# A change to a kernel

A Trainium2 kernel in raw Bass. Each change is traced through the code before it is run; then its result is given, and at the end why.

## The inputs

From the reference program:

~~~python
D_MODEL = 1024
BATCH = 1
SEQ = 512
DEPTH = 1
CHUNK = 64
LEFT_CHUNKS = 8
BAND = (LEFT_CHUNKS + 1) * CHUNK
ATT_HEADS = 8
ATT_HEAD_DIM = 64
ATT_WIDTH = ATT_HEADS * ATT_HEAD_DIM
MAX_REL = 128
LRU_WIDTH = D_MODEL
LRU_BLOCKS = 16
LRU_BLOCK = LRU_WIDTH // LRU_BLOCKS
CONV_WIDTH = 4
LRU_C = 8.0
D_FF = 2816
N_SUB = 3
EPS = 1e-6
PROJ_SIZES = (ATT_WIDTH, ATT_WIDTH, ATT_WIDTH, LRU_WIDTH, LRU_WIDTH, D_MODEL, D_MODEL)
PROJ_WIDTH = sum(PROJ_SIZES)
DEPTH_2 = 2
GRID_W = 64
CTX_LEN = 256
HEAD_DIM = 64
ROPE_FREQS = HEAD_DIM // 4
ROPE_THETA = 10000.0
Q_BLOCK = 128
ATTN_SCALE = HEAD_DIM ** -0.5
FOURIER_GROUP_DIM = 64
FOURIER_GROUPS = (3 * D_MODEL // 8) // FOURIER_GROUP_DIM
FOURIER_WIDTH = FOURIER_GROUPS * FOURIER_GROUP_DIM
DIFF_HEADS = D_MODEL // 256
DIFF_QK_WIDTH = DIFF_HEADS * 2 * HEAD_DIM
DIFF_V_DIM = 2 * HEAD_DIM
DIFF_V_WIDTH = DIFF_HEADS * DIFF_V_DIM
GQA_Q_HEADS = D_MODEL // 128
GQA_GROUP = 4
GQA_KV_HEADS = GQA_Q_HEADS // GQA_GROUP
N_MOD = 6
def setup_inputs(seed=0):
    out = dict(first_inputs(seed))
    for name, value in second_inputs(seed + 1).items():
        if name != "x":
            out[name + "_2"] = value
    return out
def setup_inputs(seed=0):
    import zlib
    import numpy as np
    out = dict(_drawn_inputs(seed))
    spreads = {}
    factors = {'norm_post': 3.062,
     'conv_b': 3.051,
     'lru_ba': 8.0,
     'lru_bx': 8.0,
     'b_mod_2': 2.752,
     'g_pre_mix_2': 7.346,
     'g_post_mix_2': 7.45,
     'g_pre_mlp_2': 6.726,
     'g_post_mlp_2': 7.8,
     'q_norm_2': 8.0,
     'k_norm_2': 8.0,
     'diff_lambda_2': 3.195,
     'diff_subln_2': 8.0,
     'conv_dw_bias_2': 8.0,
     'conv_ln_g_2': 8.0,
     'conv_ln_b_2': 25.245}
    for name, (base, spread) in spreads.items():
        noise = np.random.default_rng([zlib.crc32(name.encode()), seed]).standard_normal(out[name].shape)
        drawn = base * np.exp(spread * noise) if base else spread * noise
        out[name] = __import__('jax').numpy.asarray(drawn.astype(out[name].dtype))
    for name, factor in factors.items():
        out[name] = (out[name] * factor).astype(out[name].dtype)
    return out
~~~

## The kernel

This version passes the check below. Parts that the changes do not touch are left out, as marked.

~~~python
from contextlib import ExitStack, contextmanager
import math
import numpy as np
import concourse.bass as bass
from concourse import mybir
F32 = mybir.dt.float32
F32R = mybir.dt.float32r
BF16 = mybir.dt.bfloat16
ACT = mybir.ActivationFunctionType
ALU = mybir.AluOpType
AX = mybir.AxisListType
P = 128
D = 1024
KD = D // P
L = 512
LC = 256
TT = L + LC
FF1 = 2816
FF2 = 4096
CW = 256
# ... lines 21 to 26 left out
SCALE = 64 ** -0.5
GELU_C = math.sqrt(2.0 / math.pi)
def tiles_of(w, rows, cols):
    part = w[rows, :][:, cols] if not isinstance(cols, slice) else w[rows, cols]
# ... lines 31 to 43 left out
    return np.concatenate([a, b], axis=2).reshape(P, PANEL)
def feature_rows(w, c):
    return w[:, c:c + CW].T.reshape(2, P, D).transpose(1, 0, 2).reshape(P, PANEL)
def cols_panels(w, c0, c1):
    if c1 - c0 == w.shape[1] and w.shape[1] in (9 * D, 6 * D):
        plain = N_FIRST * CW if w.shape[1] == 9 * D else 0
        return [tiles_of(w, slice(0, D), slice(c, c + CW)) for c in range(0, plain, CW)] + [feature_rows(w, c) for c in range(plain, c1, CW)]
    if w.shape == (D, D) and c1 - c0 == D:
        return [tiles_of(w, slice(r, r + D // 2), slice(c, c + 512)) for c in range(0, D, 512) for r in range(0, D, D // 2)]
    return [full(tiles_of(w, slice(0, D), slice(c, min(c + CW, c1)))) for c in range(c0, c1, CW)]
# ... lines 54 to 57 left out
    up = [[up_gu(wgu, c, 0), up_gu(wgu, c, 1)] for c in range(n)]
# ... lines 59 to 73 left out
PAIRED = np.concatenate([np.arange(64) + 64 * (4 * kv + g) for g in range(4) for kv in range(2)])
def mix2_panels(v, l):
    w = v["w_in_2"][l]
    def merge(gate0, wb):
        out = []
        for j in range(2):
# ... lines 80 to 86 stand in the diff
    ps += cols_panels(w, 1280, 1664) + dft_panels(L) + (dft_panels(LC) if l == 0 else [])
    ps += merge(3456, v["w_br_fourier_2"][l])
    return ps + merge(6528, v["w_br_conv_2"][l]) + cols_panels(v["w_out_2"][l], 0, D)
BAND = np.minimum(2 * P + np.arange(P)[:, None] - np.arange(2 * P)[None, :], 2 * P)
def rope_tables():
# ... lines 92 to 96 left out
    return np.stack([np.tile(cos, (2, 1)), np.tile(sin, (2, 1))], axis=1)
# ... lines 98 to 107 left out
class Counts:
# ... lines 109 to 111 left out
    def sem(self, kind):
        if kind not in self.sems:
            self.sems[kind] = self.ctx.enter_context(self.nc.semaphore("sm_" + kind))
            self.count[kind] = 0
        return self.sems[kind]
    def up(self, kind, key=None, by=1):
        s = self.sem(kind)
        self.count[kind] += by
        if key is not None:
            self.name(kind, key, kind, self.count[kind])
        return s, by
# ... lines 123 to 128 left out
    def at(self, kind, key, plus=0):
        if self.known is None:
            return self.sem(kind), 1
        sem_kind, v = self.known[(kind, key)]
        out = v + plus
        assert not isinstance(out, int) or out > 0, (kind, key, plus)
        return self.sem(sem_kind), out
    @contextmanager
    def loop(self, eng, n):
        before = dict(self.count)
# ... lines 139 to 155 left out
        self.name, self.gated, self.T, self.p0, self.mod0 = name, gated, T, first, mod0
# ... lines 157 to 160 left out
        self.lead, self.half, self.trips = mods
# ... lines 162 to 170 left out
class Rows:
    def __init__(self, tag, T):
        self.tag, self.rows, self.units = tag, [], []
        for t in range(4):
            for half in ((None,) if tag == "d" else (0, 1)):
                for g in range(1 if T <= L else 2):
                    self.units.append((t, half, g))
                    for i in (range(4) if g == 0 else range(4, 6)):
                        js = (0, 1) if half is None else (half,)
                        self.rows.append((len(self.units) - 1, i, js, 0 if g == 0 else L, TT))
        self.steps = [(r, j) for r, row in enumerate(self.rows) for j in row[2]]
# ... lines 182 to 189 left out
    def __getitem__(self, r):
        n, i, js, k0, k1 = self.rows[r]
        return self.units[n], i, js, k0, k1
    def unit(self, n):
        return self.units[n]
    def unit_no(self, r):
        return self.rows[r][0]
    def unit_start(self, r):
        return r == 0 or self.rows[r - 1][0] != self.rows[r][0]
    def unit_end(self, r):
        return r == len(self.rows) - 1 or self.rows[r + 1][0] != self.rows[r][0]
    def slot(self, j):
# ... lines 202 to 207 stand in the diff
    def last_unit_of(self, t):
        return max(n for n, u in enumerate(self.units) if u[0] == t)
    def query_event(self, X, t, g):
        q = "dq" if self.tag == "d" else "gq"
        if g == 1 and self.tag == "d":
            return "ctx_kept", X(q, t)
        return "roped", X(q, t)
def program(nc, ctx, io, C, first, n_panels, stop):
    sem, up, at, known = C.sem, C.up, C.at, C.known
    def sb(name, shape, dt=F32, stack=ctx):
        return stack.enter_context(nc.sbuf_tensor("b_" + name, [P] + shape, dt))
# ... lines 219 to 235 left out
    with arena as s:
# ... lines 237 to 251 left out
        with ExitStack() as s2:
            sb("section", [12448], F32, s2)
            with ExitStack() as s3:
                grow = sb("grow", [2, D], F32, s3)
            with ExitStack() as s3:
# ... lines 257 to 267 stand in the diff
            ga = sb("ga", [2, L], F32, s2)
            gx = sb("gx", [2, L], F32, s2)
            gm = sb("gm", [2, L], F32, s2)
# ... lines 271 to 273 left out
        with ExitStack() as s2:
# ... lines 275 to 278 left out
            qm = sb("qm", [2, L], F32, s2)
# ... lines 280 to 284 left out
            ctxin = sb("ctxin", [KD, LC], F32, s2)
    with ExitStack() as s:
# ... lines 287 to 301 stand in the diff
                    gate_d = sb("gate_d", [4, TT], F32, s4)
                with ExitStack() as s4:
                    vp = sb("vp", [3, TT + 90], F32, s4)
# ... lines 305 to 323 left out
    ps = ctx.enter_context(nc.psum_tensor("ps", [P, 8, 512], F32))
    y = y_whole[:, :].rearrange("p (k t) -> p k t", t=TT)
    yt = y_whole[:, :].rearrange("p (t d) -> p t d", d=D)
    def const(name):
        return cst[:, CST[name]:CST[name] + dict(CST_SIZES)[name]]
    def pcol(name, j, n=1):
        return par[:, PAR[name] + j:PAR[name] + j + n]
    def spans(T):
        return [(0, L), (L, TT)][:1 if T <= L else 2]
    def wide(bank, T):
        return ps[:, bank:bank + len(spans(T)), :].rearrange("p a n -> p (a n)")[:, 0:T]
# ... lines 335 to 343 left out
            "mlp1": Mlp("mlp1", False, TT, first["mlp1"], 56, ((0,), 2, 7)),
            "mlp2": Mlp("mlp2", False, L, first["mlp2"], 84, ((), 0, 7))}
# ... lines 346 to 354 stand in the diff
    head_bank = lambda u, w: (3 * (u % 2) + (1, 2, 1, 0)[w - 1], 3 * P if w == 1 else 0)
    piece = lambda T: L if T <= L else LC
# ... lines 357 to 364 stand in the diff
    NORMS = {
        "n0": (None, (L, 0, 8, ("norm_pre", 0))),
# ... lines 367 to 375 left out
    OUT_BANK = lambda T, half, t: 4 * half + t if T <= L else (6 * half + t) % 8
    group_of = lambda t: 0 if t < L // P else 1
    JUNK_BANK = {"n0": 4, "n4": 4}
    COND_ROWS = {"ffn1": ("n0", 0, 1), "ffn2": ("n2", 1, 3), "mlp1": ("n4", 1, 3)}
# ... lines 380 to 397 left out
    GROUPS = [(0, L), (L, TT)]
# ... lines 399 to 449 left out
        for st in [s for s in ORDER if s in NORMS and NORMS[s][0]]:
# ... lines 451 to 454 left out
    def _(act):
# ... lines 456 to 484 left out
        def norm(st, finish=None):
# ... lines 486 to 501 left out
        def norm_tail(st):
            pre = NORMS[st][1]
            if pre:
# ... lines 505 to 507 left out
                for k in range(KD):
# ... lines 509 to 511 left out
                    bank = turn_banks(st)[k % len(turn_banks(st))][0]
                    whole = (hf[:, k % 3, :], "hf")
                    for dst, kind in ((whole,) if hi_by_vector(T, k) else ((hhi[:, k, :], "h_hi"), whole)):
                        for g, (a, b) in groups(T):
                            act.activation(dst[:, a:b], ps[:, bank + g, 0:b - a], ACT.Identity,
                                           bias=mods[:, pre[1] + k, g:g + 1],
                                           scale=v[:, 2 + g, k:k + 1]).then_inc(*up(kind, (st, k, g)))
# ... lines 519 to 711 left out
        def mix2(st):
# ... lines 713 to 716 left out
            def next_split():
                panel[0] += 1
                split(panel[0])
# ... lines 720 to 723 left out
            def gates(tag, j, between=None):
                for a in range(2):
                    next_split()
                    for n in range(2):
                        t = 2 * a + n
                        act.wait_ge(*at("out", (panel[0] - 1, n)))
                        if (tag, j) != ("d", 0):
                            act.wait_ge(*at("gated", X(*((tag, 0) if j else (BRANCHES[BRANCHES.index(tag) - 1], 1)), t)))
                        if (tag, j, t) == ("g", 0, 0):
                            act.wait_ge(*at("c_lo", X("g", 3)))
                        act.activation(gate_tile(tag)[:, t, 0:T], wide(2 * t % 4, T), ACT.Sigmoid).then_inc(*up("gate", X(tag, j, t)))
# ... lines 735 to 737 left out
            def row_exp(rows, r, j):
                u, i, js, k0, k1 = rows[r]
# ... lines 740 to 745 left out
                act.activation(pr2[:, r % 2, rows.slot(j), 0:k1 - k0], s, ACT.Exp, bias=small[:, c:c + 1],
                               accum_out=small[:, c + 4:c + 5]).then_inc(*up("exp", X(rows.tag, r, j)))
            def keep_output(rows, r):
                uno = rows.unit_no(r)
                t, half, g = rows.unit(uno)
                o = slice(0, P) if half is None else slice(64 * half, 64 * half + 64)
                a, b = GROUPS[g]
# ... lines 753 to 761 stand in the diff
                        row_exp(rows, *steps[0])
                    if r >= 1 and rows.unit_end(r - 1):
                        keep_output(rows, r - 1)
                    u, i, js, k0, k1 = rows[r]
                    act.wait_ge(*at("tr", X(rows.tag, r)))
                    if rows.unit_start(r) and rows.unit_no(r) >= 1:
                        act.wait_ge(*at("pv", X(rows.tag, rows.unit_no(r) - 1)))
                    n = (k1 - k0) // P
                    q0 = (i % 4) * P
                    src = ps[:, 4:6, :].rearrange("p a n -> p (a n)")[:, 0:k1 - k0].rearrange("p (k q) -> p k q", q=P)
# ... lines 772 to 777 stand in the diff
                act.wait_ge(*at("tr", X("d", len(rows) - 1)))
                act.activation(pr2[:, t // 2, t % 2, 0:T], aq[:, t, 0:T], ACT.Square).then_inc(*up("sub_sq", X(t)))
            def sub_root():
                act.wait_ge(*at("sub_sum", X()))
                act.activation(hst[:, 0:4 * T // P], ps[:, 5, 0:4 * T // P], ACT.Sqrt, bias=eps[:, :], scale=1.0 / P)                   .then_inc(*up("sub_root", X()))
            def head_squares(tag, bank, size, out):
                i = head_no(tag)
                if i >= 2:
                    act.wait_ge(*at("hsum", X(HEAD_TAGS[i - 2])))
                act.wait_ge(*at(*out))
                act.activation(pr2[:, i % 2, 0, 0:size], wide(bank, size), ACT.Square).then_inc(*up("hsq", X(tag)))
            def head_root(tag, size):
                i = head_no(tag)
                if i >= 2:
                    act.wait_ge(*at("hrows", X(HEAD_TAGS[i - 2])))
                act.wait_ge(*at("hsum", X(tag)))
                m = 2 * size // P
                act.activation(hst[:, HST(tag):HST(tag) + m], ps[:, 5, 0:m], ACT.Sqrt, bias=eps[:, :], scale=1.0 / 64)                   .then_inc(*up("hroot", X(tag)))
            def keep_rows(tag, size):
                i = head_no(tag)
                if i >= 1:
                    act.wait_ge(*at("hnormed", X(HEAD_TAGS[i - 1])))
# ... lines 800 to 813 left out
            for a in range(2):
                next_split()
                for n in range(2 if T > L else 0):
                    act.wait_ge(*at("roped", X("dq", 2 * a + n)))
                    act.activation(aq[:, 2 * a + n, L:TT], ps[:, 2 * (2 * a + n) % 4 + 1, 0:LC], ACT.Copy)\
                       .then_inc(*up("ctx_kept", X("dq", 2 * a + n)))
            for a in range(2):
                next_split()
                for t in range(6):
                    act.wait_ge(*at("out", (panel[0] - 1, t)))
                    act.activation(dv[:, t, a * CW:(a + 1) * CW], ps[:, DV_BANK[t], 0:CW], ACT.Copy).then_inc(*up("dv", X(a, t)))
# ... lines 825 to 828 left out
            def normed_hi(t):
                act.wait_ge(*at("subbed", X(t)))
                act.activation(ch[:, t, 0:T], aq[:, t, 0:T], ACT.Copy).then_inc(*up("c_hi", X("d", t)))
# ... lines 832 to 837 left out
            gates("d", 0, between_gates)
            gates("d", 1)
# ... lines 840 to 865 stand in the diff
            keep_hi("g", 4, ch, lambda k: aq[:, k, 0:T])
            for n in range(3):
                next_split()
# ... lines 869 to 874 left out
            for a in range(2):
                next_split()
                for n in range(2 - a):
# ... lines 878 to 881 left out
                    act.activation(uf_tile[t][:, 0:T], wide(2 * t % 4, T), ACT.Copy).then_inc(*up("uf", X(t)))
# ... lines 883 to 902 left out
            for n in range(3):
                act.wait_ge(*at("cnormed", X(n)))
                act.activation(cvs[:, n, 0:T], cvs[:, n, 0:T], ACT.Silu, bias=pcol("ln_b", 3 * l + n),
                               scale=pcol("ln_g", 3 * l + n)).then_inc(*up("ready", X("c", n)))
# ... lines 907 to 921 left out
        for n, st in enumerate(ORDER):
# ... lines 923 to 932 left out
    def _(dve):
# ... lines 934 to 968 left out
        def prepare(st):
            post, pre = NORMS[st]
            v = vec[:, int(st[1]) % 2, :, :]
            for t0, t1, n in MOD_NEED.get(st, ()):
# ... lines 973 to 977 left out
                for c in range(1 if t0 < 72 else 2):
                    src = ps[:, 7, 2 * t0 + c:2 * t1 + c:2] if st == "n0" else mods[:, t0:t1, c]
# ... lines 980 to 990 left out
        def norm_stats(st, finish=None):
# ... lines 992 to 1104 left out
        def mix1():
# ... lines 1106 to 1157 left out
                dve.tensor_copy(qm[o:o + 64, u % 2, :], qf[o:o + 64, u // 2, :]).then_inc(*up("qm", u))
# ... lines 1159 to 1185 left out
            def keep(u):
                o, t = 64 * (u % 2), u // 2
                dve.wait_ge(*at("pv", u))
                src = ps[o:o + 64, 6 + u % 2, :].rearrange("p (a n) -> p a n", a=2)
                hi, lo = hhi[o:o + 64, 2 * t:2 * t + 2, L:TT], hlo[o:o + 64, 2 * t:2 * t + 2, L:TT]
# ... lines 1191 to 1226 left out
        def mix2(st):
# ... lines 1228 to 1231 left out
            def turn(tag, t, src, dst, scratch, rope_event):
                dve.wait_ge(*at(rope_event, st))
                chain(dve.stream_shuffle(scratch, src, swap))
                chain(dve.tensor_tensor(scratch, scratch, rope[:, 1, :], ALU.mult))
                chain(dve.tensor_tensor(dst, src, rope[:, 0, :], ALU.mult))
                dve.tensor_tensor(dst, dst, scratch, ALU.add).then_inc(*up("roped", X(tag, t)))
            def head_reciprocal(tag, size):
                dve.wait_ge(*at("hroot", X(tag)))
                s = hst[:, HST(tag):HST(tag) + 2 * size // P]
                dve.reciprocal(s, s).then_inc(*up("hrec", X(tag)))
# ... lines 1242 to 1262 left out
            def masked_query(rows, r, j):
                uno = rows.unit_no(r)
                t, half, g = rows.unit(uno)
# ... lines 1266 to 1271 left out
                dve.tensor_scalar(qm2[o, j, 0:b - a], aq[o, t, a:b], SCALE, None, ALU.mult).then_inc(*up("qm", X(rows.tag, uno, j)))
            def row_max(rows, r, j):
                u, i, js, k0, k1 = rows[r]
                c = ROW_COL(r, j)
                dve.wait_ge(*at("scores", X(rows.tag, r, j)))
                if r >= 2:
                    dve.wait_ge(*at("exp", X(rows.tag, r - 2, rows[r - 2][2][-1])))
# ... lines 1279 to 1281 left out
            def row_probs(rows, r):
                u, i, js, k0, k1 = rows[r]
                n = k1 - k0
                c = ROW_COL(r, js[0]) + 4
                dve.wait_ge(*at("exp", X(rows.tag, r, js[-1])))
                chain(dve.reciprocal(small[:, c:c + len(js)], small[:, c:c + len(js)]))
                if len(js) == 2:
                    chain(dve.tensor_scalar(pr2[:, r % 2, 1, 0:n], pr2[:, r % 2, 1, 0:n], small[:, c + 1:c + 2],
                                            small[:, 48:49], ALU.mult, ALU.mult))
                    dve.scalar_tensor_tensor(pr2[:, r % 2, 0, 0:n], pr2[:, r % 2, 0, 0:n], small[:, c:c + 1],
                                             pr2[:, r % 2, 1, 0:n], ALU.mult, ALU.add).then_inc(*up("probs", X(rows.tag, r)))
# ... lines 1293 to 1298 stand in the diff
                    chain(dve.memset(qm2[o:o + 64, half, :], 0.0))
                for r, j in rows.first_steps():
                    if rows.unit_start(r):
                        masked_query(rows, r, j)
            def attention(rows):
                for step in rows.first_steps():
# ... lines 1305 to 1313 stand in the diff
            dve.wait_ge(*at("lv", st))
            v = pr2[:, 0, 0, 0:256].rearrange("p (a b d) -> p a b d", a=2, b=2)
# ... lines 1316 to 1327 left out
            for t in range(4):
                dve.wait_ge(*at("roped", X("dq", t)))
# ... lines 1330 to 1333 left out
            for a in range(2):
                for t in (2 * a, 2 * a + 1):
                    dve.wait_ge(*at("sub_rows", X(t)))
                    dve.scalar_tensor_tensor(aq[:, t, 0:T], aq[:, t, 0:T], small[:, 49:50], wide(4 + 2 * (t % 2), T), ALU.mult, ALU.mult)                       .then_inc(*up("subbed", X(t)))
                for t in (2 * a, 2 * a + 1):
                    dve.wait_ge(*at("c_hi", X("d", t)))
                    dve.tensor_tensor(cl[:, t, 0:T], aq[:, t, 0:T], ch[:, t, 0:T].bitcast(F32), ALU.subtract).then_inc(*up("c_lo", X("d", t)))
            merge("d", 0, p0 + 8)
            merge("d", 1, p0 + 8)
# ... lines 1343 to 1363 stand in the diff
                v = padded(n, T)
                ins = dve.tensor_tensor(v[:, :, 15:15 + w], pieces(wide(4 * (n % 2), T), T), v[:, :, 15:15 + w], ALU.mult)
                if T > L:
# ... lines 1367 to 1370 left out
            def tap(i):
                n, t = i // 31, i % 31
                dve.wait_ge(*at(*(("vp", X(n)) if t == 0 else ("tap", X(i - 1)))))
                src, dst = padded(n, T)[:, :, t:t + w], pieces(cvs[:, n, 0:T], T)
# ... lines 1375 to 1414 left out
                C.name("c_lo", X("f", f), *C.labels[("yf_lo", X(groups(T)[-1][0], f))])
# ... lines 1416 to 1444 left out
        for st in ORDER:
# ... lines 1446 to 1457 left out
    def _(pe):
# ... lines 1459 to 1467 left out
        def wtile(p, kt, cw, k, c0, n=P):
# ... lines 1469 to 1485 left out
        def turn_h(st, k):
# ... lines 1487 to 1492 left out
            bank = ring[k % len(ring)][0]
# ... lines 1494 to 1501 left out
        def gate_rows(st, banks, reader=None):
# ... lines 1503 to 1524 left out
        def mlp(m):
# ... lines 1526 to 1572 left out
            def down(c, p, i=None):
                pe.wait_ge(lo_ready, lin(p + 1, m.per_trip, i))
                pe.wait_ge(*at("hid_lo", ("start", st), lin(2 * c + 2, 4, i)))
                for o in range(O):
                    tok, half = slice(o // 2 * P, (o // 2 + 1) * P), o % 2
# ... lines 1578 to 1601 left out
        def claim(banks, event):
            for b in banks:
                if b in free:
                    pe.wait_ge(*at(*free[b]))
                free[b] = event
# ... lines 1607 to 1612 left out
        def project(p, kt, cw, src, T, banks, events, ready=None, whole=True, more=None, amid=None):
            if ready and len(set(banks)) == len(banks):
                pe.wait_ge(hi_ready, p + 1)
                for n, bank in enumerate(banks):
                    claim(range(bank, bank + len(spans(T))), events[n])
                for k in range(kt):
                    pe.wait_ge(*at(*ready(k)))
                    for n, bank in enumerate(banks):
                        for h, (a, b) in enumerate(spans(T)):
                            by_high(ps[:, bank + h, 0:b - a], wtile(p, kt, cw, k, n * P), src(k, a, b), k == 0)
                    if more:
                        more(k)
                pe.wait_ge(lo_ready, p + 1)
                for n, bank in enumerate(banks):
                    for h, (a, b) in enumerate(spans(T)):
                        for k in range(kt):
                            ins = by_low(ps[:, bank + h, 0:b - a], wtile(p, kt, cw, k, n * P), src(k, a, b), k == kt - 1)
                    ended(ins, p, n, whole and n == len(banks) - 1)
                return
            pe.wait_ge(lo_ready, p + 1)
# ... lines 1633 to 1640 stand in the diff
                        hi, lo = src(k, a, b)
# ... lines 1642 to 1648 stand in the diff
        def by_token(p, cw, c0, c1, T, banks, events, n0=0, more=None):
            pe.wait_ge(lo_ready, p + 1)
            for t in range(T // P):
# ... lines 1652 to 1659 left out
        def from_h(k, a, b):
            return hhi[:, k, a:b], hlo[:, k, a:b]
        def out_product(st, T, p, src, ready):
            gate_rows(st, (6, 7, 6, 7), reader=True)
            for half in range(2):
                for rows in range(2):
                    q = p + 2 * half + rows
                    pe.wait_ge(lo_ready, q + 1)
                    for t in TILES(T):
                        bank = OUT_BANK(T, half, t)
# ... lines 1670 to 1680 left out
        def mix1():
# ... lines 1682 to 1704 left out
            def scores(u):
                pe.wait_ge(*at("qm", u))
                pe.wait_ge(*at("k", u // 2))
                for i in SCORE_ORDER:
                    b, c = head_bank(u, i + 1)
                    if i:
                        claim([b], ("biased", (u, i)))
                    ins = pe.matmul(ps[:, b, c:c + (i + 1) * P], qm[:, u % 2, i * P:(i + 1) * P], kf[:, u // 2, 0:(i + 1) * P],
                                    start=True, stop=True)
                    if i != 2:
                        ins.then_inc(*up("scores", (u, i)))
                C.name("scores", (u, 2), *C.labels[("scores", (u, 0))])
            def turn(u):
                pe.wait_ge(*at("probs", (u, 3)))
                for j in TURN_ORDER:
                    b, c = head_bank(u, 4 - j)
                    if j != 3:
                        claim([b], ("pt", (u, 3 if j == 1 else j)))
                    for i in range(j, 4):
                        ins = pe.transpose(ps[:, b, c + (i - j) * P:c + (i - j + 1) * P], pr[:, u % 2, i, j * P:(j + 1) * P], const("ident"))
                    if j != 1:
                        ins.then_inc(*up("tr", (u, j)))
                C.name("tr", (u, 1), *C.labels[("tr", (u, 3))])
# ... lines 1728 to 1768 left out
        def mix2(st):
# ... lines 1770 to 1807 left out
            def head_sum(tag, size):
                pe.wait_ge(*at("hsq", X(tag)))
                claim([5], ("hroot", X(tag)))
                for i in range(size // P):
                    ins = pe.matmul(ps[:, 5, 2 * i:2 * i + 2], pr2[:, head_no(tag) % 2, 0, i * P:(i + 1) * P],
                                    const("block")[:, 0:P:64], start=True, stop=True)
                ins.then_inc(*up("hsum", X(tag)))
            def head_rows(tag, size):
                pe.wait_ge(*at("hrec", X(tag)))
                claim([4, 5] if size > L else [4], ("hkept", X(tag)))
                for i in range(size // P):
                    for m in range(2):
                        c = HST(tag) + 2 * i + m
                        ins = pe.matmul(ps[64 * m:64 * m + 64, 4 + i // 4, (i % 4) * P:(i % 4 + 1) * P],
                                        hst[:, c:c + 1].to_broadcast([P, 64]), const("ident"), start=True, stop=True)
# ... lines 1823 to 1832 stand in the diff
                    pe.wait_ge(*at("qm", X(rows.tag, rows.unit_no(r), j)))
                b = rows.bank(r, j)
                claim([b, b + 1] if k1 - k0 > L else [b], ("exp", X(rows.tag, r, j)))
                q = qm2[:, j, (i % 4) * P:(i % 4 + 1) * P]
                if k0 == 0:
                    pe.matmul(ps[:, b, :], q, keys(u)[:, 0:L], start=True, stop=True)
                    ins = pe.matmul(ps[:, b + 1, 0:LC], q, keys(u)[:, L:TT], start=True, stop=True)
                else:
                    ins = pe.matmul(ps[:, b, 0:LC], q, keys(u)[:, L:TT], start=True, stop=True)
                ins.then_inc(*up("scores", X(rows.tag, r, j)))
            def weigh(rows, r, values):
                u, i, js, k0, k1 = rows[r]
                uno, (a, b), n = rows.unit_no(r), GROUPS[u[2]], (k1 - k0) // P
                pe.wait_ge(*at("pt", X(rows.tag, r)))
                if rows.tag == "g" and uno == 0:
                    pe.wait_ge(*at("gv", X()))
                claim([6 + uno % 2], ("kept", X(rows.tag, uno)))
                for k in range(n):
# ... lines 1851 to 1862 stand in the diff
                    pe.wait_ge(*at("probs", X(rows.tag, r)))
                    claim([4, 5], ("pt", X(rows.tag, r)))
                    for k in range((k1 - k0) // P):
                        ins = pe.transpose(ps[:, 4 + k // 4, (k % 4) * P:(k % 4 + 1) * P],
                                           pr2[:, r % 2, 0, k * P:(k + 1) * P], const("ident"))
                    ins.then_inc(*up("tr", X(rows.tag, r)))
                weigh(rows, len(rows) - 1, values)
# ... lines 1870 to 1873 left out
            for a in range(2):
                kind = "ctx_kept" if T > L else "roped"
                project(p + 2 + a, KD, CW, from_h, T, (0, 2), [(kind, X("dq", 2 * a + n)) for n in range(2)])
            for a in range(2):
                by_token(p + 4 + a, CW, 0, CW, TT, DV_BANK, [("dv", X(a, t)) for t in range(6)])
# ... lines 1879 to 1885 stand in the diff
                        sub_sums()
                    elif t < 3:
                        sub_rows(2 * t - 2)
# ... lines 1889 to 1906 stand in the diff
                project(p, KD, CW, from_h, T, (b, b + 2), [("vp", X(n)), ("sg", X(n))])
                p += 1
# ... lines 1909 to 1986 left out
        for st in ORDER:
# ... lines 1988 to 1997 left out
def lay_out(v):
# ... lines 1999 to 2005 left out
    ps = []
# ... lines 2007 to 2025 left out
    par = {
# ... lines 2027 to 2031 left out
        "q_norm": np.tile(v["q_norm_2"], (1, 2)).T, "k_norm": np.tile(v["k_norm_2"], (1, 2)).T,
        "subln": v["diff_subln_2"].T, "conv_dw": columns(v["conv_dw_2"]), "conv_dw_b": columns(v["conv_dw_bias_2"]),
        "ln_g": columns(v["conv_ln_g_2"]), "ln_b": columns(v["conv_ln_b_2"]),
        "rb_far": np.tile(v["rel_bias"][0][:, -1], (P, 1)),
# ... lines 2036 to 2038 left out
    half = np.kron(np.eye(2), np.ones((64, 64)))
# ... lines 2040 to 2042 left out
    arrays = {
# ... lines 2044 to 2049 left out
        "lv": np.tile(v["diff_lambda_2"].reshape(1, 2, 256), (P, 1, 1)),
# ... lines 2051 to 2069 left out
~~~

## The check

Each version is built for the chip and then run in the instruction-level simulator with its race detector on. The run must end, and the outputs must be finite and agree with the reference within bounds. A version can fail by a data race, a semaphore race, a deadlock, NaN or inf, wrong values, a read of memory that it has not written, or a refusal by the build. The simulator fills memory that was never written with NaN and refuses most reads of bytes that still belong to an earlier tile. The race detector takes semaphore waits and drains, with what follows from them, as order. Queue order serves between TensorE's matmuls and transposes, except in the row-tile case below; on another engine it does not order a compute instruction's write after an earlier compute instruction's read, whatever the distance. It also counts as data races, when nothing orders them, two engines on one PSUM bank and 32-partition quadrant, reads included; two matmuls from different row tiles of one tiling mode into one bank and quadrant; and two Pool instructions in which different Q7 cores both read or both write the same 16 partitions, the cores being counted from each operand's start partition. A wait on an engine's compute instruction covers its earlier compute instructions. Most reads of SBUF or PSUM bytes last written under another tensor's name are refused, padding included.

## Change 1, to the kernel above

~~~diff
--- before.py
+++ after.py
@@ -80,7 +80,7 @@
             out += cols_panels(w, gate0 + 512 * j, gate0 + 512 * (j + 1)) + rows_panels(wb, 512 * j, 512 * (j + 1))
         return out
     ps = cols_panels(w, 0, 512) + cols_panels(w, 1664, 2176) + cols_panels(w, 512, 1024) + merge(4480, v["w_br_diff_2"][l])
-    ps += cols_panels(w[:, 2176:2688][:, PAIRED], 0, 512) + cols_panels(w, 1024, 1280)
+    ps += cols_panels(np.concatenate([w[:, 1024:1152], w[:, 2176:2688][:, PAIRED], w[:, 1152:1280]], axis=1), 0, 3 * CW)
     for n in range(3):
         ps += cols_panels(np.concatenate([w[:, 2688 + n * P:2688 + (n + 1) * P], w[:, 3072 + n * P:3072 + (n + 1) * P]], axis=1), 0, CW)
     ps += merge(5504, v["w_br_gqa_2"][l][PAIRED, :])
@@ -202,6 +202,12 @@
         return j if self.tag == "d" else 0
     def bank(self, r, j):
         return 2 * (j if self.tag == "d" else r % 2)
+    def first_row(self, n):
+        return [row[0] for row in self.rows].index(n)
+    def last_row(self, n):
+        return max(r for r, row in enumerate(self.rows) if row[0] == n)
+    def units_at(self, r, ahead):
+        return [n for n in range(1, len(self.units)) if max(self.first_row(n) - ahead, -1) == r]
     def last_row_with(self, n, j):
         found = [r for r in range(len(self.rows)) if self.rows[r][0] < n and j in self.rows[r][2]]
         return found[-1] if found else None
@@ -257,11 +263,10 @@
                 macc = sb("macc", [4, 2, CW], F32, s3)
             with ExitStack() as s3:
                 crow = sb("crow", [2, D], F32, s3)
-            with ExitStack() as s3:
-                sb("vp_in_use", [1280], F32, s3)
-                rstd = sb("rstd", [TT], F32, s3)
-            with ExitStack() as s3:
-                gk = sb("gk", [1, TT], F32, s3)
+        with ExitStack() as s2:
+            sb("attention", [12288], F32, s2)
+            gk = sb("gk", [1, TT], F32, s2)
+            ks = sb("ks", [2, TT], F32R, s2)
         with ExitStack() as s2:
             xpad = sb("xpad", [2, L + 4], F32, s2)
             xc = sb("xc", [2, L], F32, s2)
@@ -287,15 +292,21 @@
         dk = sb("dk", [4, TT], F32, s)
         dv = sb("dv", [6, 512], F32, s)
         with ExitStack() as s2:
-            qm2 = sb("qm2", [2, L], F32, s2)
+            with ExitStack() as s3:
+                qm2 = sb("qm2", [2, L], F32, s3)
+            qs0 = sb("qs0", [2, L], F32R, s2)
             pr2 = sb("pr2", [2, 2, TT], F32, s2)
             gv = sb("gv", [6, P], F32, s2)
-            rope = sb("rope", [2, L], F32, s2)
+            with ExitStack() as s3:
+                rope = sb("rope", [2, L], F32, s3)
+            qs1 = sb("qs1", [2, L], F32R, s2)
         with ExitStack() as s2:
             ch = sb("ch", [4, TT], F32R, s2)
             cl = sb("cl", [4, TT], F32R, s2)
             with ExitStack() as s3:
                 aq = sb("aq", [4, TT], F32, s3)
+                with ExitStack() as s4:
+                    rstd = sb("rstd", [TT], F32, s4)
                 with ExitStack() as s4:
                     pt2 = sb("pt2", [6, L], F32, s4)
                 with ExitStack() as s4:
@@ -346,9 +357,9 @@
     LAYER, TOKENS = {"mix2": 0, "mix3": 1}, {"mix2": TT, "mix3": L}
     BRANCHES = ("d", "g", "f", "c")
     DFT_PANELS = [(0, 1, 2), (0, 1)]
-    DV_BANK, GK_BANK = [4, 5, 6, 7, 4, 5], 2
-    GV_BANK = {TT: 6, L: 0}
-    GQ_BANK = {TT: [0, 2, 6, 0], L: [0, 1, 6, 7]}
+    DV_BANK = [4, 5, 6, 7, 4, 5]
+    GQ_BANK = {TT: [2, 6, 0, 2], L: [2, 3, 6, 7]}
+    GK_BANK, GV_BANK = 0, {TT: 6, L: 0}
     ROWS = lambda st, tag: Rows(tag, TOKENS[st])
     LAST_UNIT = {(st, tag): len(ROWS(st, tag).units) - 1 for st in LAYER for tag in "dg"}
     SCORE_ORDER, TURN_ORDER = (2, 0, 1, 3), (1, 3, 0, 2)
@@ -357,8 +368,12 @@
     pieces = lambda ap, T: ap.rearrange("p (c w) -> p c w", w=piece(T))
     padded = lambda n, T: vp[:, n, 0:T + 30 * (T // piece(T))].rearrange("p (c w) -> p c w", w=piece(T) + 30)
     gate_tile = lambda tag: gate_d if tag == "d" else gate2
-    HEAD_TAGS = [("gq", 0), ("gq", 1), ("gq", 2), ("gq", 3), ("gk", 0)]
+    HEAD_TAGS = [("gk", 0), ("gq", 0), ("gq", 1), ("gq", 2), ("gq", 3)]
     head_no = HEAD_TAGS.index
+    head_size = lambda tag, T: TT if tag[0] == "gk" else T
+    head_bank2 = lambda tag, T: GK_BANK if tag[0] == "gk" else GQ_BANK[T][tag[1]]
+    query_split = lambda v: (qs0, qs1)[v % 2]
+    own_rows = lambda half: slice(64 * half, 64 * half + 64)
     HST = lambda tag: 12 * (head_no(tag) % 2)
     ROW_COL = lambda r, j: 68 + 8 * (r % 2) + j
     l0, l1 = 2 * NM1, 2 * (NM1 + NM2)
@@ -753,9 +768,33 @@
                 act.wait_ge(*at("pv", X(rows.tag, uno)))
                 act.wait_ge(*at("qm", X(rows.tag, uno, 1 if half is None else half)))
                 act.activation(aq[o, t, a:b], ps[o, 6 + uno % 2, 0:b - a], ACT.Copy).then_inc(*up("kept", X(rows.tag, uno)))
+            def query_hi(rows, v):
+                t, half, g = rows.unit(v)
+                a, b = GROUPS[g]
+                o = own_rows(half)
+                act.wait_ge(*at(*rows.query_event(X, t, g)))
+                if v == 1:
+                    act.wait_ge(*at("roped", X("gq", 3)))
+                if v >= 2:
+                    act.wait_ge(*at("scores", X("g", rows.last_row(v - 2), rows.unit(v - 2)[1])))
+                act.activation(query_split(v)[o, 0, 0:b - a], aq[o, t, a:b], ACT.Copy, scale=SCALE).then_inc(*up("c_hi", X("q own", v)))
+                act.activation(query_split(v)[own_rows(1 - half), 0, 0:b - a], aq[o, t, a:b], ACT.Copy, scale=SCALE)\
+                   .then_inc(*up("c_hi", X("q", v)))
+            def key_hi():
+                act.wait_ge(*at("roped", X("gk", 0)))
+                for half in range(2):
+                    o = own_rows(half)
+                    act.activation(ks[o, half, :], gk[o, 0, :], ACT.Copy).then_inc(*up("c_hi", X("k", half)))
+            def keep_values():
+                act.wait_ge(*at("v_turned", X()))
+                act.activation(gv[:, :, :], wide(4, TT).rearrange("p (t n) -> p t n", n=P), ACT.Copy).then_inc(*up("gv", X()))
             def attention(rows):
                 for step in rows.first_steps():
                     row_exp(rows, *step)
+                if rows.tag == "g":
+                    keep_values()
+                    for v in rows.units_at(-1, 5):
+                        query_hi(rows, v)
                 for r in range(len(rows)):
                     steps = rows.next_steps(r)
                     if rows.tag == "d" and steps:
@@ -772,6 +811,8 @@
                     act.activation(pt2[:, 0:n, q0:q0 + P], src, ACT.Copy).then_inc(*up("pt", X(rows.tag, r)))
                     for step in steps[1 if rows.tag == "d" else 0:]:
                         row_exp(rows, *step)
+                    for v in rows.units_at(r, 5) if rows.tag == "g" else ():
+                        query_hi(rows, v)
                 keep_output(rows, len(rows) - 1)
             def sub_squares(t):
                 act.wait_ge(*at("kept", X("d", rows.last_unit_of(t))))
@@ -840,26 +881,21 @@
             act.wait_ge(*at("out", (p0 + 11, 3)))
             act.dma_start(rope[:, :, :], io["rope"]).then_inc(*up("rope2", st, 16))
             pq = p0 + 12
-            def squares_of(t):
-                head_squares(("gq", t), GQ_BANK[T][t], T, ("out", (pq + t // 2, t % 2)))
-            def norm_head(tag, size):
+            rows = ROWS(st, "g")
+            next_split()
+            for i, tag in enumerate(HEAD_TAGS):
+                size = head_size(tag, T)
+                head_squares(tag, head_bank2(tag, T), size, ("out", (pq + i // 2, i % 2)))
+                if i in (1, 3):
+                    next_split()
+                if i == 2:
+                    key_hi()
+                if i == 4:
+                    query_hi(rows, 0)
                 head_root(tag, size)
                 keep_rows(tag, size)
-            for a in range(2):
-                if a == 0:
-                    next_split()
-                squares_of(2 * a)
-                norm_head(("gq", 2 * a), T)
-                squares_of(2 * a + 1)
-                next_split()
-                norm_head(("gq", 2 * a + 1), T)
-            head_squares(("gk", 0), GK_BANK, TT, ("out", (pq + 2, 0)))
-            norm_head(("gk", 0), TT)
             act.wait_ge(*at("out", (pq + 2, 1)))
             act.activation(pr2[:, 1, 0, :], wide(GV_BANK[T], TT), ACT.Copy).then_inc(*up("v_kept", X()))
-            act.wait_ge(*at("v_turned", X()))
-            act.activation(gv[:, :, :], wide(4, TT).rearrange("p (t n) -> p t n", n=P), ACT.Copy).then_inc(*up("gv", X()))
-            rows = ROWS(st, "g")
             attention(rows)
             for t in range(4):
                 C.name("ready", X("g", t), *C.labels[("kept", X("g", rows.last_unit_of(t)))])
@@ -1293,6 +1329,15 @@
                 else:
                     dve.tensor_scalar(pr2[:, r % 2, 0, 0:n], pr2[:, r % 2, 0, 0:n], small[:, c:c + 1], None, ALU.mult)\
                        .then_inc(*up("probs", X(rows.tag, r)))
+            def query_lo(rows, v):
+                t, half, g = rows.unit(v)
+                a, b = GROUPS[g]
+                o = own_rows(half)
+                dve.wait_ge(*at("c_hi", X("q", v)))
+                src, hi = aq[o, t, a:b], query_split(v)[o, 0, 0:b - a].bitcast(F32)
+                dve.scalar_tensor_tensor(query_split(v)[o, 1, 0:b - a], src, SCALE, hi, ALU.mult, ALU.subtract)
+                dve.scalar_tensor_tensor(query_split(v)[own_rows(1 - half), 1, 0:b - a], src, SCALE, hi, ALU.mult, ALU.subtract)\
+                   .then_inc(*up("qm", X("g", v, half)))
             def first_queries(rows):
                 for half in range(2):
                     o = 64 * (1 - half)
@@ -1305,9 +1350,11 @@
                     row_max(rows, *step)
                 for r in range(len(rows)):
                     steps = rows.next_steps(r)
-                    for q, j in steps:
+                    for q, j in steps if rows.tag == "d" else ():
                         if rows.unit_start(q):
                             masked_query(rows, q, j)
+                    for v in rows.units_at(r, 3) if rows.tag == "g" else ():
+                        query_lo(rows, v)
                     row_probs(rows, r)
                     for step in steps:
                         row_max(rows, *step)
@@ -1343,21 +1390,29 @@
             def normed(tag, size, bank, gain, dst):
                 dve.wait_ge(*at("hkept", X(tag)))
                 dve.scalar_tensor_tensor(dst, wide(bank, size), gain, rstd[:, 0:size], ALU.mult, ALU.mult).then_inc(*up("hnormed", X(tag)))
-            for t in range(4):
-                head_reciprocal(("gq", t), T)
-                if t:
-                    turn("gq", t - 1, aq[:, t - 1, 0:L], aq[:, t - 1, 0:L], pr2[:, t % 2, 1, 0:L], "rope2")
-                normed(("gq", t), T, GQ_BANK[T][t], pcol("q_norm", l), aq[:, t, 0:T])
-                dve.wait_ge(*at("hnormed", X(("gq", t))))
-            turn("gq", 3, aq[:, 3, 0:L], aq[:, 3, 0:L], pr2[:, 0, 1, 0:L], "rope2")
-            for t in range(4):
-                dve.wait_ge(*at("roped", X("gq", t)))
-            first_queries(ROWS(st, "g"))
-            head_reciprocal(("gk", 0), TT)
-            normed(("gk", 0), TT, GK_BANK, pcol("k_norm", l), gk[:, 0, :])
-            dve.wait_ge(*at("hnormed", X(("gk", 0))))
-            turn("gk", 0, gk[:, 0, 0:L], gk[:, 0, 0:L], pr2[:, 1, 1, 0:L], "rope2")
-            attention(ROWS(st, "g"))
+            gq_rows = ROWS(st, "g")
+            head_tile = lambda tag: gk[:, 0, :] if tag[0] == "gk" else aq[:, tag[1], :]
+            def turn_head(i):
+                tag = HEAD_TAGS[i]
+                turn(*tag, head_tile(tag)[:, 0:L], head_tile(tag)[:, 0:L], pr2[:, (i + 1) % 2, 1, 0:L], "rope2")
+            def key_lo():
+                for half in range(2):
+                    o = own_rows(half)
+                    dve.wait_ge(*at("c_hi", X("k", half)))
+                    dve.tensor_tensor(ks[own_rows(1 - half), half, :], gk[o, 0, :], ks[o, half, :].bitcast(F32), ALU.subtract)\
+                       .then_inc(*up("c_lo", X("k", half)))
+            for i, tag in enumerate(HEAD_TAGS):
+                size = head_size(tag, T)
+                head_reciprocal(tag, size)
+                if i:
+                    turn_head(i - 1)
+                if i == 3:
+                    key_lo()
+                normed(tag, size, head_bank2(tag, T), pcol("k_norm" if tag[0] == "gk" else "q_norm", l), head_tile(tag)[:, 0:size])
+                dve.wait_ge(*at("hnormed", X(tag)))
+            query_lo(gq_rows, 0)
+            turn_head(4)
+            attention(gq_rows)
             w = piece(T)
             def conv_input(n):
                 dve.wait_ge(*at("sg", X(n)))
@@ -1633,8 +1688,9 @@
             for n in range(cw // P):
                 if n >= len(banks):
                     break
-                claim(range(banks[n], banks[n] + len(spans(T))), events[n])
-                for h, (a, b) in enumerate(spans(T)):
+                size = T[n] if isinstance(T, list) else T
+                claim(range(banks[n], banks[n] + len(spans(size))), events[n])
+                for h, (a, b) in enumerate(spans(size)):
                     for k in range(kt):
                         if ready and n == 0 and h == 0:
                             pe.wait_ge(*at(*ready(k)))
@@ -1642,7 +1698,7 @@
                         ins = tri(ps[:, banks[n] + h, 0:b - a], wtile(p, kt, cw, k, n * P), (hi, lo), k == 0, k == kt - 1)
                         if amid and 2 * (k + 1) == kt:
                             amid(n, h)
-                    if h == len(spans(T)) - 1:
+                    if h == len(spans(size)) - 1:
                         ended(ins, p, n, whole and n == len(banks) - 1)
                     if more:
                         more(n, h)
@@ -1823,10 +1879,23 @@
                 ins.then_inc(*up("hrows", X(tag)))
             def sum_before(i, h):
                 if h == 0 and i >= 1:
-                    head_sum(HEAD_TAGS[i - 1], T if i < 5 else TT)
+                    head_sum(HEAD_TAGS[i - 1], head_size(HEAD_TAGS[i - 1], T))
             def rows_before(i, h):
                 if h == 0 and i >= 1:
-                    head_rows(HEAD_TAGS[i - 1], T if i < 5 else TT)
+                    head_rows(HEAD_TAGS[i - 1], head_size(HEAD_TAGS[i - 1], T))
+            def split_scores(rows, r, j):
+                u, i, js, k0, k1 = rows[r]
+                if rows.unit_start(r):
+                    pe.wait_ge(*at("qm", X("g", rows.unit_no(r), j)))
+                if r == 0:
+                    pe.wait_ge(*at("c_lo", X("k", 1)))
+                b = rows.bank(r, j)
+                claim([b, b + 1] if k1 - k0 > L else [b], ("exp", X("g", r, j)))
+                q = query_split(rows.unit_no(r))[:, :, (i % 4) * P:(i % 4 + 1) * P]
+                for n, (c0, c1) in enumerate([(k0, L), (L, k1)] if k0 == 0 else [(k0, k1)]):
+                    for part in range(2):
+                        ins = pe.matmul(ps[:, b + n, 0:c1 - c0], q[:, part, :], ks[:, j, c0:c1], start=(part == 0), stop=(part == 1))
+                ins.then_inc(*up("scores", X("g", r, j)))
             def row_scores(rows, r, j, keys):
                 u, i, js, k0, k1 = rows[r]
                 if rows.unit_start(r):
@@ -1851,12 +1920,20 @@
                     ins = pe.matmul(ps[:, 6 + uno % 2, 0:b - a], values(u, k0 // P + k), pt2[:, k, 0:b - a],
                                     start=(k == 0), stop=(k == n - 1))
                 ins.then_inc(*up("pv", X(rows.tag, uno)))
-            def attention(rows, keys, values):
+            def turn_values():
+                pe.wait_ge(*at("v_kept", X()))
+                claim([4, 5], ("gv", X()))
+                for t in range(6):
+                    ins = pe.transpose(ps[:, 4 + t // 4, (t % 4) * P:(t % 4 + 1) * P], pr2[:, 1, 0, t * P:(t + 1) * P], const("ident"))
+                ins.then_inc(*up("v_turned", X()))
+            def attention(rows, scores, values):
                 for step in rows.first_steps():
-                    row_scores(rows, *step, keys)
+                    scores(rows, *step)
+                if rows.tag == "g":
+                    turn_values()
                 for r in range(len(rows)):
                     for step in rows.next_steps(r):
-                        row_scores(rows, *step, keys)
+                        scores(rows, *step)
                     if r >= 1 and rows.unit_end(r - 1):
                         weigh(rows, r - 1, values)
                     u, i, js, k0, k1 = rows[r]
@@ -1879,7 +1956,7 @@
             pe.wait_ge(*at("ctx_kept", X("dk", 3)))
             pe.wait_ge(*at("roped", X("dk", 3)))
             pe.wait_ge(*at("dv", X(1, 5)))
-            attention(ROWS(st, "d"), lambda u: dk[:, u[0], :], lambda u, k: dv[:, k, u[0] * P:(u[0] + 1) * P])
+            attention(ROWS(st, "d"), lambda rows, r, j: row_scores(rows, r, j, lambda u: dk[:, u[0], :]), lambda u, k: dv[:, k, u[0] * P:(u[0] + 1) * P])
             def between_gates(t, h):
                 if h == len(spans(T)) - 1:
                     if t == 0:
@@ -1889,18 +1966,12 @@
                         sub_rows(2 * t - 1)
             p = branch("d", 4, 0, gates("d", 0, p + 6, between_gates))
             p = branch("d", 4, 1, gates("d", 1, p))
+            tiles = [(tag, head_size(tag, T), head_bank2(tag, T), ("hnormed", X(tag))) for tag in HEAD_TAGS] + [("gv", TT, GV_BANK[T], ("v_kept", X()))]
             for a in range(3):
-                project(p + a, KD, CW, from_h, T if a < 2 else TT,
-                        tuple(GQ_BANK[T][2 * a:2 * a + 2]) if a < 2 else (GK_BANK, GV_BANK[T]),
-                        [("hnormed", X(("gq", 2 * a + n))) for n in range(2)] if a < 2 else [("hnormed", X(("gk", 0))), ("v_kept", X())],
+                two = tiles[2 * a:2 * a + 2]
+                project(p + a, KD, CW, from_h, [t[1] for t in two], [t[2] for t in two], [t[3] for t in two],
                         amid=lambda n, h, a=a: sum_before(2 * a + n, h), more=lambda n, h, a=a: rows_before(2 * a + n, h))
-            pe.wait_ge(*at("v_kept", X()))
-            claim([4, 5], ("gv", X()))
-            for t in range(6):
-                ins = pe.transpose(ps[:, 4 + t // 4, (t % 4) * P:(t % 4 + 1) * P], pr2[:, 1, 0, t * P:(t + 1) * P], const("ident"))
-            ins.then_inc(*up("v_turned", X()))
-            pe.wait_ge(*at("roped", X("gk", 0)))
-            attention(ROWS(st, "g"), lambda u: gk[:, 0, :], lambda u, k: gv[:, k, :])
+            attention(ROWS(st, "g"), split_scores, lambda u, k: gv[:, k, :])
             p += 3
             for n in range(3):
                 b = 4 * (n % 2)
~~~

### Trace

1. The diff, hunk by hunk.
 - Panels: gk's columns now come first, then the paired gq columns, then gv, in 3 * CW columns.
 - `Rows`: `first_row`, `last_row` and `units_at` are added.
 - Space: gk moves behind a 12288-float placeholder; `ks` is new; `qs0` shares bytes with qm2, `qs1` with rope, `rstd` with pt2.
 - Constants: GK_BANK 0, GQ_BANK, GV_BANK, HEAD_TAGS with gk first.
 - ACT: `query_hi`, `key_hi`, `keep_values`; `attention` calls them after the first exps; the head loop is rewritten.
 - DVE: `query_lo`, `key_lo`, a new head loop; masked_query only for "d".
 - PE: `project` takes a list of sizes; `split_scores`; `turn_values` moves behind the first scores.

2. Panels against tiles. The concatenation is 128 + 512 + 128 = 768 columns, three panels of two tiles. PE's `tiles` list is gk, gq0, gq1, gq2, gq3, gv. ACT's `("out", (pq + i // 2, i % 2))` gives gk (pq,0), gq0 (pq,1), gq3 (pq+2,0), and gv uses `(pq + 2, 1)`. These agree.

3. Projection banks. With T=TT: gk 0-1, gq0 2-3, gq1 6-7, gq2 0-1 (claim hnormed gk), gq3 2-3 (hnormed gq0), gv 6-7 (hnormed gq1). With T=L: gk 0-1, gq 2, 3, 6, 7, gv 0-1 after hnormed gk. Sums and rows stay in 4 and 5. Each reuse has a claim.

4. Could the head loops deadlock? ACT at i=1 squares gq0, splits panel pq+2, then waits hsum(gq0), which PE issues midway through gq1, whose panel pq+1 the `next_split()` ahead of the loop has already split. ACT at i=2 runs `key_hi`, waiting roped gk; DVE's `turn_head(0)` comes after `head_reciprocal` of i=1, whose hroot ACT has already given. DVE's `key_lo` at i=3 needs c_hi from ACT's i=2. `query_hi(rows, 0)` at i=4 needs roped gq0, which is DVE's i=2. No cycle.

5. Split arithmetic. For half 0, ks rows 0-63 hold k hi and rows 64-127 hold k lo. Query part 0 holds q hi in both halves, part 1 q lo in both. The two matmuls sum (qhi+qlo)(khi+klo), accumulated in one bank. SCALE is 1/8, applied alike in `query_hi` and in `query_lo`'s subtraction. Both inputs of the DVE subtraction start at the same partition o, so the Trainium skill's VectorE quadrant hazard does not arise; only the output moves.

6. Is qs0/qs1 reused too early? For T=TT first rows are 0, 4, 6, 10. ACT's v=2 is at r=1 and waits scores of row 3; v=3 is at r=5 and waits row 5. DVE's `query_lo` waits c_hi of the same v, and so inherits that wait. v=1 also waits roped gq3, the last rope read before qs1 is written. For T=L, v=2 is at r=3 and waits row 3. Ordered.

7. keep_output overwrites aq on ACT, after ACT's own reads in query_hi. It waits `qm`, which query_lo raises after waiting c_hi ("q", v). That closes the ACT read as well as the DVE read.

8. rstd over pt2 and gate_d. ACT writes rstd for gk after hrows, which follows hrec on DVE, which follows merge("d", 1) in DVE's stream; so gate_d's DVE reads are covered. The first pt2 write waits tr(0), which follows probs(0), after the last normed on DVE. Closed. Exact addresses of the new stack cannot be formed, since lines 237-251 are left out.

9. The moved value transpose. ACT: `act.activation(pr2[:, 1, 0, :], wide(GV_BANK[T], TT), ACT.Copy)` raises v_kept. PE: `turn_values` reads `pr2[:, 1, 0, t * P:(t + 1) * P]`, t=0..5, into banks 4 and 5. Formerly PE issued these before any g score, and ACT waited v_turned before `attention(rows)`. Now PE runs `scores(rows, *step)` over first_steps first, and ACT runs `row_exp(rows, *step)` over first_steps before `keep_values()`, the first wait on v_turned.

10. Which pr2 slots do those exps write? `pr2[:, r % 2, rows.slot(j), 0:k1 - k0]`, and slot is 0 for "g". Row 0 writes pr2[:, 0, 0], which held gq3's squares, already summed: harmless. Row 1 writes pr2[:, 1, 0, 0:TT] (k0=0, k1=TT), exactly the 768 columns that hold the kept values. So: is row 1 among first_steps?

11. The body of first_steps is left out (182-189). The printed users point one way. `first_queries` tests `if rows.unit_start(r)` on first_steps, a useless test if only row 0 were there. For "g", ACT delays every next exp until after `at("tr", X(rows.tag, r))` and pt, which is what exp(r+2) into slot r % 2 needs; "d", with two steps a row, runs one exp before it. The look-ahead numbers fit too: query_lo at first-3 precedes scores at first-2, and the query_hi at r=1 waits row 3 = r+2. Two score bank pairs, `2 * (r % 2)`, hold two rows. Two opening rows is the strong reading.

12. With row 1 in first_steps: PE issues scores 0 and 1, then waits v_kept, claims 4 and 5, and transposes. DVE's row_max(1) waits scores(1), raised by the matmul before the transposes. ACT's row_exp(1) follows that maximum. Nothing printed on that path depends on v_turned. PE's read of pr2[:, 1, 0] and ACT's write of the same bytes are then unordered. A wait on scores(1) covers only PE's earlier instructions. Row_exp's lines 740-745 are left out but unchanged, and before the change needed no v_turned wait, because the wait stood before attention.

13. Remaining places. ACT's keep_values waits v_turned after those exps; PE reaches turn_values without needing later ACT work, so no deadlock. `weigh` still waits gv for unit 0, and tr(0) claims 4 and 5 on gv. The removed wait for roped gk on PE is replaced by c_lo ("k", 1), which follows it through c_hi.

14. Weighing. The only open fault is the write-after-read on pr2[:, 1, 0]: PE's value transposes against ACT's exp of row 1. It rests on first_steps opening with two rows for "g", which the printed users support but do not show. If it opens with one, row 1's exp comes after keep_values and the change stands. The race detector would report the unordered pair before output values were compared. The forecast is a data race.

Verdict before the run: it fails with a data race (chance of passing: 27 in 100).

### Result

The version failed with a data race.

~~~text
RaceCondition: Single-core race (core 0)
WRITE(b_pr2) without proper synchronization with prior op READ(b_pr2) which is PE instruction #7141, but this WRITE is only synchronized with PE instructions through #7140.
Prior Instruction I-14703 :  PE Matmult wait:S[sm_hkept]>=5 out=[dt.float32@ps_set+2048:[[4096, 128], [1, 128]]] in=[dt.float32@b_cst_set:[[512, 128], [1, 128]], dt.float32@b_pr2_set+1536:[[3072, 128], [1, 128]]] start_tensor_calc=True stop_tensor_calc=True is_transpose=True tile_size=(128, 128) tile_position=(0, 0) 
Current Instruction I-1790 : ACT Activation wait:S[sm_nmax]>=50 out=[dt.float32@b_pr2_set+1536:[[3072, 128], [1, 768]], dt.float32@b_small_set+80:[[82, 128], [1, 1]]] in=[dt.float32@ps_set+1024:[[4096, 128], [1, 768]], dt.float32@b_small_set+76:[[82, 128], [1, 1]], 1, 0] func=ActivationFunctionType.Exp  update:S[sm_exp]++1
~~~

## Trying a fix

Steps 9 to 12 found it. Offset 1536 of `b_pr2_set` is `pr2[:, 1, 0]`; the READ, Matmult I-14703 into `ps_set+2048` (bank 4), is the first value transpose, and ACT's I-1790 is row 1's 768-column exp. That exp needs `v_turned` first.

~~~diff
--- before.py
+++ after.py
@@ -791,4 +791,6 @@
             def attention(rows):
                 for step in rows.first_steps():
+                    if rows.tag == "g" and step[0] == 1:
+                        act.wait_ge(*at("v_turned", X()))
                     row_exp(rows, *step)
                 if rows.tag == "g":
~~~

`v_turned` is raised by the last of the six transposes, so row 1's exp then follows every read of the kept values. PE reaches them after scores whose bank claims need only projection readers, not an exp, so no cycle forms. Row 0's exp stays ahead of the wait. The risk is a second fault behind the first: the bytes of `qs0`, `qs1`, `ks` and `rstd` meet other tensors, partly in left-out lines. Passing is more likely than not. Chance of passing: 72 in 100.

The patched version passed the check.

The patched version passed, so the added wait orders row 1's exp behind the value transposes and no further fault shows in the check; it was not run on a chip. The patch cures the fault: the slot is rewritten only after its last read. It gives up the overlap of that exp with the transposes, while row 0's exp and both rows' scores stay ahead. The later wait in `keep_values()` is now redundant but harmless.

## Why change 1 failed

The rule is that a write must be ordered after the earlier reads of its bytes, and between two engines that order has to come from a wait, directly or through what follows from one. In the passing kernel `act.wait_ge(*at("v_turned", X()))` stood before `attention(rows)` and so covered every exp. The Trainium skill's architecture overview calls unsynchronised access by independent engines a real hazard, so a chip could transpose row 1's exponentials instead of values; how often is not known, since none was run.

The trace in hindsight. Steps 9 to 12 decided it, and they hold. Step 1 errs on a side point: `attention` calls `query_hi` and `keep_values`, but `key_hi` runs in the head loop, as step 4 says. Step 11 rested on the left-out body of `first_steps` and inferred two opening rows from its users; the message confirms this: the exp reads bank 2 and writes accumulator column 80, as only an odd row does, and it is not ordered after the transposes, so it comes before the wait in `keep_values()`. Step 12 also relied on the left-out lines of `row_exp`; the message shows the `nmax` wait there. The patched version adds one wait and leaves the accesses of steps 3 to 8 and 13 as they were, and the simulator accepts them. Step 8's address doubt is thereby settled for the check.

To carry over. When a read and the wait for its end are moved behind the first steps of a pipelined loop, list which buffer slots those steps write, and check that none still holds the data the moved read needs, or that the step which writes it is ordered after that read.
